# A change to a kernel

A Trainium2 kernel in raw Bass. Each change is traced through the code before it is run; then its result is given, and at the end why.

## The inputs

From the reference program:

~~~python
D_MODEL = 1024
BATCH = 1
SEQ = 256
DEPTH = 1
DEC_BATCH = 1
DEC_SEQ = 1024
PAST_LEN = 256
GRID_W = 64
D_MIX = D_MODEL
D_ATTN = D_MIX // 2
D_HYENA = D_MIX - D_ATTN
HEAD_DIM = 64
N_HEADS = D_ATTN // HEAD_DIM
WIN_ROWS = 8
WIN_COLS = 16
Q_COLS = 16
K_COLS = Q_COLS + WIN_COLS
Q_BLOCK = 128
HYENA_ORDER = 2
SHORT_CONV = 3
FILTER_EMB = 33
FILTER_BANDS = (FILTER_EMB - 1) // 2
FILTER_HIDDEN = 64
DECAY_TARGET = 1e-2
SHORT_DECAY_PCT = 0.3
LONG_DECAY_PCT = 1.5
MOD_SHIFT = 0.05
N_EXPERTS = 16
EC_FACTOR = 2
EXPERT_FF = 2816
N_MOD = 6
EPS = 1e-6
NEG_INF = -1e30
kernel_name = 'hybrid_natten_hyena_ec_diffusion_step'
_drawn_inputs = setup_inputs
def setup_inputs(seed: int = 0) -> dict:
    key = jax.random.key(seed)
    ks = jax.random.split(key, 32)
    d = D_MODEL
    c3 = 3 * D_HYENA
    def nrm(k, shape, scale):
        return scale * jax.random.normal(k, shape, jnp.float32)
    return {
        'x_prompt': nrm(ks[0], (BATCH, SEQ, d), 1.0),
        'x_sample': nrm(ks[1], (DEC_BATCH, DEC_SEQ, d), 1.0),
        'cache_k': nrm(ks[2], (DEC_BATCH, DEPTH, N_HEADS, PAST_LEN, HEAD_DIM), 1.0),
        'cache_v': nrm(ks[3], (DEC_BATCH, DEPTH, N_HEADS, PAST_LEN, HEAD_DIM), 1.0),
        'c': nrm(ks[4], (DEC_BATCH, d), 1.0),
        'c_ctx': nrm(ks[5], (d,), 1.0),
        'norm1_g': 1.0 + nrm(ks[6], (DEPTH, d), 0.01),
        'norm2_g': 1.0 + nrm(ks[7], (DEPTH, d), 0.01),
        'w_ada': nrm(ks[8], (DEPTH, d, N_MOD * d), 0.5 * d ** -0.5),
        'b_ada': nrm(ks[9], (DEPTH, N_MOD * d), 0.02),
        'w_in': nrm(ks[10], (DEPTH, d, 3 * D_ATTN + c3), d ** -0.5),
        'w_out': nrm(ks[11], (DEPTH, D_MIX, d), D_MIX ** -0.5),
        'out_g_attn': 1.0 + nrm(ks[12], (DEPTH, D_ATTN), 0.01),
        'out_g_hyena': 1.0 + nrm(ks[13], (DEPTH, D_HYENA), 0.01),
        'rpb': nrm(ks[14], (DEPTH, N_HEADS, 2 * WIN_ROWS - 1, 2 * WIN_COLS - 1), 0.5),
        'conv_w': nrm(ks[15], (DEPTH, SHORT_CONV, c3), SHORT_CONV ** -0.5),
        'conv_b': nrm(ks[16], (DEPTH, c3), 0.02),
        'filt_w1': nrm(ks[17], (DEPTH, FILTER_EMB, FILTER_HIDDEN), FILTER_EMB ** -0.5),
        'filt_b1': nrm(ks[18], (DEPTH, FILTER_HIDDEN), 0.5),
        'filt_w2': nrm(ks[19], (DEPTH, FILTER_HIDDEN, FILTER_HIDDEN), FILTER_HIDDEN ** -0.5),
        'filt_b2': nrm(ks[20], (DEPTH, FILTER_HIDDEN), 0.5),
        'filt_w3': nrm(ks[21], (DEPTH, FILTER_HIDDEN, 2 * HYENA_ORDER * D_HYENA), FILTER_HIDDEN ** -0.5),
        'filt_freq': 1.0 + nrm(ks[22], (DEPTH, FILTER_HIDDEN), 0.01),
        'hyena_bias': nrm(ks[23], (DEPTH, HYENA_ORDER, D_HYENA), 0.5),
        'w_router': nrm(ks[24], (DEPTH, d, N_EXPERTS), d ** -0.5),
        'w1': nrm(ks[25], (DEPTH, N_EXPERTS, d, EXPERT_FF), d ** -0.5),
        'w3': nrm(ks[26], (DEPTH, N_EXPERTS, d, EXPERT_FF), d ** -0.5),
        'w2': nrm(ks[27], (DEPTH, N_EXPERTS, EXPERT_FF, d), EXPERT_FF ** -0.5),
        'final_g': 1.0 + nrm(ks[28], (d,), 0.01),
    }
def setup_inputs(seed=0):
    import zlib
    import numpy as np
    out = dict(_drawn_inputs(seed))
    spreads = {}
    factors = {'norm1_g': 5.763,
     'norm2_g': 8.0,
     'out_g_attn': 8.0,
     'out_g_hyena': 8.0,
     'conv_b': 5.477,
     'filt_freq': 8.0,
     'final_g': 5.471}
    for name, (base, spread) in spreads.items():
        noise = np.random.default_rng([zlib.crc32(name.encode()), seed]).standard_normal(out[name].shape)
        drawn = base * np.exp(spread * noise) if base else spread * noise
        out[name] = __import__('jax').numpy.asarray(drawn.astype(out[name].dtype))
    for name, factor in factors.items():
        out[name] = (out[name] * factor).astype(out[name].dtype)
    return out
~~~

## The kernel

This version passes the check below. Parts that the changes do not touch are left out, as marked.

~~~python
from contextlib import ExitStack
import numpy as np
import concourse.bass as bass
from concourse import mybir
F32 = mybir.dt.float32
F32R = mybir.dt.float32r
U32 = mybir.dt.uint32
ALU = mybir.AluOpType
ACT = mybir.ActivationFunctionType
AX = mybir.AxisListType
D = 1024
KT = D // 128
TP, TS = 256, 1024
T = TP + TS
NTT = T // 128
DA = DH = 512
NH, HD = 8, 64
GW, WR, WC = 64, 8, 16
QC, KC = 16, 32
# ... lines 20 to 22 left out
NE, FF = 16, 2816
# ... lines 24 to 30 left out
NF = 20
# ... lines 32 to 40 left out
    def sb(self, name, shape, dt=F32):
        return self.stack.enter_context(self.nc.sbuf_tensor(f"{self.name}_{name}", shape, dt))
    def ps(self, name, shape, dt=F32):
        return self.stack.enter_context(self.nc.psum_tensor(f"{self.name}_{name}", shape, dt))
    def sem(self, name):
        self.sems.append(self.nc.alloc_semaphore(f"{self.name}_{name}"))
        return self.sems[-1]
    def block(self):
        return self.stack.enter_context(self.nc.Block())
class Chain:
    def __init__(self, eng, sem, base=0):
        self.eng, self.sem, self.n, self.base = eng, sem, 0, base
    def __call__(self, ins):
        ins.then_inc(self.sem, 1)
        self.n += 1
        self.eng.wait_ge(self.sem, self.base + self.n)
class Stream:
    def __init__(self, ph, nr, ns, used, per=1):
# ... lines 59 to 72 left out
    def split_hi(self, act, laps, base, c):
        act.wait_ge(self.landed[c % self.nr], (laps + c // self.nr) * 16 + 16)
        act.wait_ge(self.used, (base + c + 1) * self.per)
        act.activation(self.hi[:, c % self.ns, :], self.raw[:, c % self.nr, :], ACT.Copy).then_inc(self.hi_done, 1)
    def split_lo(self, dve, base, c):
        dve.wait_ge(self.hi_done, base + c + 1)
        dve.tensor_tensor(self.lo[:, c % self.ns, :], self.raw[:, c % self.nr, :],
                          self.hi[:, c % self.ns, :].bitcast(F32), ALU.subtract).then_inc(self.lo_done, 1)
    def ready(self, pe, base, c):
        pe.wait_ge(self.lo_done, base + c + 1 + self.nr)
    def tile(self, part, c, j, n=128):
        return part[:, c % self.ns, j * n:(j + 1) * n]
VD = NH * (HD + 1)
PRE = 6
QK_ORDER = [0, 4] + list(range(8, NF)) + [1, 5, 2, 6, 3, 7]
# ... lines 88 to 104 left out
def head_loads(eng, a, g, h, q, k, ck, sem):
    row = h * HD
    for half in (slice(0, 64), slice(64, 128)):
        eng.dma_start(q[half], g["QKH"][row:row + HD, :]).then_inc(sem, 16)
        eng.dma_start(k[half], g["QKH"][DA + row:DA + row + HD, :]).then_inc(sem, 16)
        eng.dma_start(ck[half], a["cache_kT"][row:row + HD, :]).then_inc(sem, 16)
def projection(nc, a, g, carry):
# ... lines 112 to 114 left out
    with Phase(nc, "proj") as ph:
# ... lines 116 to 121 left out
        vstage = ph.sb("vstage", [128, 2, NH, HD + 1])
# ... lines 123 to 144 left out
        def weights(c):
            return a["w_in"][NF + c] if c < NV else a["w_in"][QK_ORDER[c - NV]]
        def is_conv(m):
            return QK_ORDER[m] >= 8
# ... lines 149 to 152 left out
        def keys_stored(m):
            return 16 * sum(4 <= QK_ORDER[x] < 8 for x in range(m))
        def outputs(m, b):
# ... lines 156 to 162 left out
            if QK_ORDER[m] >= 4:
                return [(out[:, c0:c0 + w], src[:, 0:w])]
            pairs = []
            for x in range(w // 256):
                part, piece = src[:, x * 256:(x + 1) * 256], c0 // 256 + x
                if piece == 0:
                    pairs.append((out[:, 0:256], part))
                    continue
                half, r0 = (piece - 1) // 2, (piece - 1) % 2 * 4
                to = out[:, TP + half * 512:TP + half * 512 + 512].rearrange("d (j r c) -> d j r c", r=8, c=QC)
                pairs.append((to[:, :, r0:r0 + 4, :], part.rearrange("d (r j c) -> d j r c", r=4, c=QC)))
# ... lines 174 to 180 left out
        def _(sp):
# ... lines 182 to 190 left out
            for m in range(NF):
                if NV + NR + m < NV + NF:
                    st.load(sp, 0, NV + NR + m, weights(NV + NR + m))
                f = QK_ORDER[m]
                if is_conv(m):
                    sp.wait_ge(s_cv, 2 * convs(m) + 2)
                    for c0, c1 in ((0, TP), (TP, T)):
                        x0 = c0 + (1 if c0 else 0)
                        sp.dma_start(g["QKH"][f * 128:(f + 1) * 128, c0:c1],
                                     stage[m % 2][:, x0:x0 + c1 - c0]).then_inc(s_st[m % 2], 16)
# ... lines 201 to 210 left out
        def _(pool):
            for t in range(NTT):
# ... lines 213 to 215 left out
                if t < 2:
                    pool.dma_start(a["state_v"][t * 128:(t + 1) * 128, :].rearrange("p (h d) -> p h d", h=NH),
                                   vstage[:, t % 2, :, 0:HD]).then_inc(s_vsk[t], 16)
# ... lines 219 to 233 left out
        def _(act):
# ... lines 235 to 245 left out
            def modulate(q):
                t0, nt = GRP[q]
                c = 1 if q == 0 else 0
                for k in range(KT):
# ... lines 250 to 253 left out
                    act.activation(tmp[n % 2][:, 0:nt * 128], bank[n % 6][:, 0:nt * 128], ACT.Identity,
                                   bias=g["mod"][:, k, c:c + 1], scale=g["gmod"][:, c, k:k + 1]).then_inc(s_h, 1)
                    act.wait_ge(s_h, n + 1)
                    act.activation(hh[:, k, t0 * 128:(t0 + nt) * 128], tmp[n % 2][:, 0:nt * 128], ACT.Copy).then_inc(s_hh, 1)
# ... lines 258 to 267 left out
            for m in range(NF):
# ... lines 269 to 272 left out
                if is_conv(m) and convs(m):
                    act.wait_ge(s_cv, 2 * convs(m))
                if is_conv(m) and not convs(m):
                    act.wait_ge(s_edge, 1)
# ... lines 277 to 283 stand in the diff
                    if n == 0:
                        act.wait_ge(s_cw, 16)
                    act.wait_ge(s_eva, 2 * m + 2)
                    act.wait_ge(s_evd, m + 1)
                    act.wait_ge(s_st[m % 2], stored(m - 2))
                    act.wait_ge(s_sk, keys_stored(m))
                    act.activation(stage[m % 2], pad[:, 1:T + 2], ACT.Identity, bias=cw[:, n, 3:4],
                                   scale=cw[:, n, 1:2]).then_inc(s_mid, 1)
        @block.vector
        def _(dve):
            st.start_dve(dve)
            dve.memset(vstage[:, :, :, HD:HD + 1], 1.0).then_inc(s_one, 1)
            chain = Chain(dve, s_xs)
            def normed(q):
# ... lines 298 to 301 left out
                dve.reciprocal(r2[:, c], rr[:, c]).then_inc(s_r, 1)
# ... lines 303 to 309 left out
            def low(q):
                t0, nt = GRP[q]
                for k in range(KT):
                    n = q * KT + k
                    dve.wait_ge(s_hh, n + 1)
                    dve.tensor_tensor(hl[:, k, t0 * 128:(t0 + nt) * 128], tmp[n % 2][:, 0:nt * 128],
                                      hh[:, k, t0 * 128:(t0 + nt) * 128].bitcast(F32), ALU.subtract).then_inc(s_hl, 1)
            def v_out(t):
# ... lines 318 to 324 left out
                dve.tensor_copy(vstage[:, t % 2, :, 0:HD], bank[6 + t % 2][:].rearrange("p (h d) -> p h d", h=NH)).then_inc(s_vev, 1)
# ... lines 326 to 328 left out
            normed(2)
# ... lines 330 to 344 left out
            for m in range(NF):
                if m + 2 < NF:
                    st.split_lo(dve, 0, NV + m + 2)
                if m >= 2 and not is_conv(m):
                    dve.wait_ge(s_st[m % 2], stored(m - 2))
                    dve.wait_ge(s_sk, keys_stored(m - 1))
                if is_conv(m) and convs(m):
# ... lines 352 to 358 stand in the diff
                    dve.wait_ge(s_mid, x + 1)
                    out = stage[m % 2]
                    dve.scalar_tensor_tensor(out, pad[:, 0:T + 1], cw[:, n, 0:1], out, ALU.mult, ALU.add).then_inc(s_cv, 1)
                    dve.wait_ge(s_cv, 2 * x + 1)
                    dve.scalar_tensor_tensor(out, pad[:, 2:T + 3], cw[:, n, 2:3], out, ALU.mult, ALU.add).then_inc(s_cv, 1)
        @block.tensor
        def _(pe):
# ... lines 366 to 402 left out
            for m in range(NF):
                c = NV + m
                st.ready(pe, 0, c)
                for b, (c0, w) in enumerate(BLK):
# ... lines 407 to 415 left out
def rstd_vector(dve, chain, s_root, root, ss, out, tmp, n):
    chain(dve.tensor_scalar(out, ss, 1.0 / n, EPS, ALU.mult, ALU.add))
    dve.reciprocal(tmp, out).then_inc(s_root, 1)
# ... lines 419 to 427 left out
def attention(nc, a, g, carry):
    NT = NH * NTT
    HV = HD + 1
    with Phase(nc, "attn") as ph:
# ... lines 432 to 435 left out
        qs = ph.sb("qs", [128, 2, T], F32R)
        kh, kl = (ph.sb(n, [128, 2, T], F32R) for n in ("kh", "kl"))
        ckh, ckl = (ph.sb(n, [128, 2, NCTX], F32R) for n in ("ckh", "ckl"))
        vw = carry.vw
        vc, vp = ph.sb("vc", [128, 2, NH, HV]), ph.sb("vp", [128, 2, NH, HV])
        sw = ph.sb("sw", [128, 2, NWIN])
# ... lines 442 to 448 stand in the diff
        ss = g["ssa"]
        psw = ph.ps("psw", [128, 512])
        psc = [ph.ps(f"psc{b}", [128, 512]) for b in range(2)]
        ptw = [ph.ps(f"ptw{b}", [128, 512]) for b in range(2)]
        ptc = [ph.ps(f"ptc{b}", [128, 512]) for b in range(2)]
        po = ph.ps("po", [128, 512])
        s_one, s_vp = ph.sem("ones"), ph.sem("vp_landed")
        s_head = [ph.sem(f"head_landed{u}") for u in range(2)]
        s_kh, s_kl, s_qh, s_ql = ph.sem("keys_hi"), ph.sem("keys_lo"), ph.sem("queries_hi"), ph.sem("queries_lo")
# ... lines 458 to 464 stand in the diff
        TILES = [(h, t) for h in range(NH) for t in range(NTT)]
        def wins(n):
            return 0 if n < 0 else 8 * (n // NTT) + max(0, n % NTT - 1)
# ... lines 468 to 479 left out
        KP = [(0, T // 2), (T // 2, T)]
# ... lines 481 to 483 left out
        def _(sp):
            for c in range(2):
                sp.dma_start(vc[:, c, :, 0:HD], a["cache_v"][:, c, :].rearrange("p (h d) -> p h d", h=NH)).then_inc(s_vp, 16)
            sp.dma_start(vp[:].rearrange("p c h d -> p c (h d)"), g["V"][0:TP, :].rearrange("(c p) f -> p c f", p=128)).then_inc(s_vp, 16)
            for h in range(1, NH):
                u = h % 2
                if h >= 2:
                    sp.wait_ge(s_kl, 3 * (h - 1))
                    sp.wait_ge(s_ql, 2 * (h - 1))
# ... lines 493 to 496 left out
            sp.wait_ge(s_kl, 3 * (NH - 1))
            sp.wait_ge(s_ql, 2 * (NH - 1))
            sp.wait_ge(s_nm, NTT * (NH - 1))
            sp.dma_start(carry.u, g["QKH"][2 * DA:2 * DA + DH, :].rearrange("(c p) t -> p c t", p=128)).then_inc(carry.s_u, 16)
            sp.dma_start(carry.basis_p, a["basis_p"][0]).then_inc(carry.s_bp, 16)
            for c0, c1, n in ((0, TP + 512, 3), (TP + 512, T, 5)):
                sp.wait_ge(s_ata, n)
                sp.wait_ge(s_atd, n)
                sp.dma_start(g["MIXT"][:, c0:c1].rearrange("(f p) t -> p f t", p=128), at[:, :, c0:c1]).then_inc(s_out, 16)
            sp.wait_ge(s_out, 32)
        @block.gpsimd
        def _(pool):
            for h in range(NH):
                u = h % 2
                for x, (c0, c1) in enumerate(KP):
                    pool.wait_ge(s_kh, 3 * h + x + 1)
# ... lines 513 to 518 stand in the diff
                h, t = TILES[n]
                u = h % 2
                if t == 0:
                    pe.wait_ge(s_ql, 2 * h + 2)
                    pe.wait_ge(s_kl, 3 * h + 3)
                if n >= 2:
                    pe.wait_ge(s_expc, n - 1)
                qv = qs[:, u, t * 128:(t + 1) * 128]
                if t < 2:
                    for x, kx in enumerate((kh, kl)):
# ... lines 529 to 531 left out
                for x, kx in enumerate((ckh, ckl)):
# ... lines 533 to 535 left out
                for x, kx in enumerate((kh, kl)):
# ... lines 537 to 553 left out
                for c in range(3):
                    tr = pe.transpose(ptw[n % 2][:, c * 128:(c + 1) * 128], p[:, n % 2, c * 128:(c + 1) * 128], g["ident"][:])
                tr.then_inc(s_tw, 1)
            def values(n):
# ... lines 558 to 564 stand in the diff
                if n == 2:
                    pe.wait_ge(carry.s_vw, 256)
                ks = keys(t)
                for x, (col, v) in enumerate(ks):
                    if x == 2:
                        pe.wait_ge(s_ptw, wins(n))
                    vt = {"p": vp[:, v[1], h, :], "c": vc[:, v[1], h, :]}[v[0]] if v[0] != "w" \
                        else vw[:, v[1], v[2], h * HV:(h + 1) * HV]
# ... lines 573 to 579 stand in the diff
                    pe.wait_ge(s_expc, NT)
                for f in range(4):
                    tr = pe.transpose(at_bank(t)[:, f * 128:(f + 1) * 128], ar[:, t, f * 128:(f + 1) * 128], g["ident"][:])
                tr.then_inc(s_tr, 1)
            scores(0)
            for n in range(NT):
                if n + 1 < NT:
# ... lines 587 to 592 left out
            values(NT - 1)
# ... lines 594 to 600 left out
        def at_in(t):
            if t < 2:
                return at_bank(t)[:].rearrange("p (f t) -> p f t", f=4)
            return at_bank(t)[:].rearrange("p (f r c) -> p f r c", f=4, c=QC)
# ... lines 605 to 617 stand in the diff
                dve.wait_ge(s_s, n + 1)
                if n >= 2:
                    dve.wait_ge(s_expc, n - 1)
                    if wins(n - 2):
# ... lines 622 to 627 left out
                dve.tensor_tensor_reduce(sw[:, b, :], psw[:, 0:NWIN], bias[h % 2][:, t - 2, :], -1.0, nc0[:, b:b + 1],
                                         ALU.add, ALU.min, nm[:, b:b + 1]).then_inc(s_nm, 1)
            def copy_ctx(n):
                dve.wait_ge(s_tc, n + 1)
# ... lines 632 to 646 stand in the diff
                if n + 1 < NT:
# ... lines 648 to 659 stand in the diff
        def _(act):
            def keys_high(h, x):
                u = h % 2
                if x == 0:
# ... lines 664 to 666 left out
                if x < 2:
                    c0, c1 = KP[x]
                    act.activation(kh[:, u, c0:c1], k[u][:, c0:c1], ACT.Copy).then_inc(s_kh, 1)
                else:
                    act.activation(ckh[:, u, :], ck[u], ACT.Copy).then_inc(s_kh, 1)
# ... lines 672 to 678 stand in the diff
                if n >= 2:
                    act.wait_ge(s_tc, n - 1)
                act.activation(p[:, b, NWIN:], psc[b][:, 0:NCTX], ACT.Exp, bias=nm[:, b:b + 1]).then_inc(s_expc, 1)
                if is_win(n):
                    if wins(n - 2):
                        act.wait_ge(s_tw, wins(n - 2))
                    act.activation(p[:, b, 0:NWIN], sw[:, b, :], ACT.Exp, bias=nm[:, b:b + 1], scale=-1.0).then_inc(s_expw, 1)
            def copy_win(n):
                if is_win(n):
                    act.wait_ge(s_tw, wins(n))
                    if n >= 2:
# ... lines 690 to 696 stand in the diff
            for x in range(3):
                keys_high(0, x)
            for x in range(2):
                query_high(0, x)
            exps(0)
            for n in range(NT):
                h, t = TILES[n]
                copy_win(n)
                if n + 1 < NT:
                    exps(n + 1)
                if h + 1 < NH:
                    if t in (2, 3, 4):
# ... lines 709 to 720 stand in the diff
TWO_PI_LO = 1.0253131677018246e-11
MAGIC = 12582912.0
def filter_jobs(MT):
# ... lines 724 to 728 left out
ZP, ZM, ZS = 0, TP, TP + 4
ZN = TP + 4 + TS
def filters(nc, a, g, carry):
# ... lines 732 to 746 left out
    with Phase(nc, "filt") as ph:
# ... lines 748 to 758 left out
        AB = ph.sb("AB", [128, 4, DH])
# ... lines 760 to 778 left out
        rows48, rows16 = (flat[0:n, D + x * 256:D + (x + 1) * 256].rearrange("p (c n) -> p c n", c=2)
                          for x, n in enumerate((48, 16)))
# ... lines 781 to 833 left out
        def _(sp):
# ... lines 835 to 867 left out
            for x, s in enumerate("ps"):
# ... lines 869 to 879 left out
            for o in range(2):
                sp.dma_start(skip[:, o, :], a["hyena_bias"][o:o + 1, :].to_broadcast([128, DH])).then_inc(s_skip, 16)
# ... lines 882 to 1068 left out
        def _(act):
            act.wait_ge(s_cond, 16)
            act.activation(sc[:], cond[:], ACT.Silu).then_inc(s_silu, 1)
            for part, (rows, c0, c1) in enumerate(((64, ZP, ZS), (128, ZS, ZS + 512))):
                act.wait_ge(s_y, part + 1)
                act.activation(hid[0:rows, c0:c1], y[0:rows, c0:c1], ACT.Sin).then_inc(s_sin, 1)
            act.wait_ge(s_ws, 2)
            act.activation(W1[:], wsum, ACT.Copy).then_inc(s_wh, 1)
            act.activation(W2[64:128], wsum[64:128], ACT.Copy, scale=0.0).then_inc(s_wz, 1)
# ... lines 1078 to 1081 left out
            act.activation(hs[0:64, ZP:ZS], hid[0:64, ZP:ZS], ACT.Copy).then_inc(s_hh, 1)
# ... lines 1083 to 1087 left out
            for h in range(2):
                c0 = ZS + 512 * h
                act.wait_ge(s_sin, 4 + h)
                act.activation(hs[0:64, c0:c0 + 512], hid[0:64, c0:c0 + 512], ACT.Copy).then_inc(s_hh, 1)
            act.wait_ge(s_in, 16 * 9)
            act.activation(sgn[:], sgn_f[:], ACT.Copy).then_inc(s_sin, 1)
            def absolute(n):
                for s, out in enumerate((MA, MB[:])):
# ... lines 1096 to 1115 left out
            act.activation(mid_h[:], midf[:], ACT.Copy).then_inc(s_mh, 1)
# ... lines 1117 to 1123 left out
        def _(pool):
            pool.wait_ge(s_w3, 32)
            pool.tensor_tensor(wsum[:, :, 0, :], w3[:, 0], w3[:, 1], ALU.add).then_inc(s_ws, 1)
            pool.tensor_tensor(wsum[:, :, 1, :], w3[:, 1], w3[:, 0], ALU.subtract).then_inc(s_ws, 1)
            pool.wait_ge(s_wh, 1)
            pool.tensor_tensor(W2[0:64], wsum[0:64], W1[0:64].bitcast(F32), ALU.subtract).then_inc(s_wl, 1)
            for n in range(len(UNITS)):
                for s in range(2):
                    pool.wait_ge(s_AB, 2 * n + s + 1)
                    x = 2 * s
                    ins = pool.tensor_tensor(opnd[:, n, x, :], AB[:, x, :], AB[:, x + 1, :], ALU.subtract if s else ALU.add)
                    if s == 0:
                        ins = pool.tensor_tensor(opnd[:, n, 1, :], AB[:, 0, :], AB[:, 1, :], ALU.subtract)
                    ins.then_inc(s_pool, 1)
        @block.vector
        def _(dve):
# ... lines 1140 to 1144 left out
            def ada_out(n):
                dve.wait_ge(s_adm, n + 1)
                if n:
                    for c in range(2):
                        ins = dve.tensor_tensor(g["mod"][:, 2 * n - 2:2 * n, c], pa[:, 256 + c:260:2],
                                                bada[:, 2 * n - 2:2 * n], ALU.add)
                if n < NA:
                    ins = dve.tensor_copy(rows[:], pa[:, 0:256])
                ins.then_inc(s_ade, 1)
            ada = Ada(ada_out)
            def reduced(layer, part):
                np_, c0, c1 = ((64, ZP, ZS), (128, ZS, ZS + 512))[part]
                bank = pf[1 + layer if part else 0]
                yy, kx = y[0:np_, c0:c1], kk[0:np_, c0:c1]
                dve.wait_ge(s_h, 2 * layer + part + 1)
                if layer:
                    dve.wait_ge(s_sin, part + 1)
                else:
                    dve.wait_ge(s_h, 2)
                chain(dve.tensor_scalar(yy, bank[0:np_, 0:c1 - c0], fb[0:np_, layer:layer + 1], fb[0:np_, 2:3], ALU.add, ALU.mult))
                chain(dve.tensor_scalar(kx, yy, 1.0 / (2 * np.pi), MAGIC, ALU.mult, ALU.add))
                chain(dve.tensor_scalar(kx, kx, MAGIC, None, ALU.subtract))
# ... lines 1167 to 1169 left out
            def windowed(n):
                t = UNITS[n][1]
                for s in range(2):
# ... lines 1173 to 1180 left out
                    for m in range(2):
                        ins = dve.tensor_tensor(AB[:, 2 * s + m, :], pf[2 * s + m][:], win[:, n % 2, m, :], ALU.mult)
                    if t > 0:
                        ins.then_inc(s_AB, 1)
                if t <= 0:
                    chain(ins)
                    chain(dve.tensor_tensor(fix, AB[0:1, 0, :], AB[0:1, 2, :], ALU.subtract))
# ... lines 1188 to 1195 left out
            def inverse(gi):
# ... lines 1197 to 1199 left out
                dve.reciprocal(rn[:, gi, :], pn[:]).then_inc(s_rn, 1)
            def spectrum_out(o, q, j):
# ... lines 1202 to 1213 left out
                ins = dve.scalar_tensor_tensor(spec[:, n % 2, :], pk[n % 2][:], col, rn[:, 2 * o + q, :], ALU.mult, ALU.mult)
                if kind != "sin":
                    chain(ins)
                    ins = dve.scalar_tensor_tensor(spec[:, n % 2, :], skip[:, o, :], col, spec[:, n % 2, :], ALU.mult, ALU.add)
                ins.then_inc(s_ev, 1)
# ... lines 1219 to 1222 left out
            for x, (c0, c1) in enumerate(((ZP, ZS), (ZS, ZS + 512), (ZS + 512, ZN))):
                dve.wait_ge(s_hh, x + 1)
                dve.tensor_tensor(hs[64:128, c0:c1], hid[0:64, c0:c1], hs[0:64, c0:c1].bitcast(F32), ALU.subtract).then_inc(s_hl, 1)
# ... lines 1226 to 1236 left out
            for gi in range(4):
                dve.wait_ge(s_mm, gi + 1)
                for s in range(2):
                    ins = dve.tensor_tensor(midf[32 * gi:32 * gi + 1, s, :], pk[s][0:1, :], wmid[:, gi % 2, :], ALU.mult)
                ins.then_inc(s_mf, 1)
# ... lines 1242 to 1247 left out
            dve.tensor_tensor(mid_l[:], midf[:], mid_h[:].bitcast(F32), ALU.subtract).then_inc(s_ml, 1)
# ... lines 1249 to 1272 left out
            for j in range(NJ[1]):
# ... lines 1274 to 1276 left out
                if j == MOD_AT:
                    ada_out(NA)
                    dve.wait_ge(s_ade, NA + 1)
                    for c in range(2):
                        for x, (sc0, gn) in enumerate(((8, 0), (32, 8))):
                            ins = dve.scalar_tensor_tensor(g["gmod"][:, c, x * 8:(x + 1) * 8], g["mod"][:, sc0:sc0 + 8, c], 1.0,
                                                           g["gains"][:, gn:gn + 8], ALU.add, ALU.mult)
                    ins.then_inc(s_mod, 1)
# ... lines 1285 to 1288 left out
                if j == NJ[1] - 2:
                    dve.wait_ge(s_ss, NX)
                    xchain(dve.tensor_scalar(rr[:], ss[:], 1.0 / D, EPS, ALU.mult, ALU.add))
                    dve.reciprocal(r2[:], rr[:]).then_inc(s_xr, 1)
# ... lines 1293 to 1299 left out
def hyena(nc, a, g, carry):
# ... lines 1301 to 1304 left out
    with Phase(nc, "hy") as ph:
# ... lines 1306 to 1333 left out
        def tile(part, c, x, w=128):
            return table[:, c % NS, part, x * w:(x + 1) * w]
# ... lines 1336 to 1348 left out
        def gates(o, c0, c1):
            row = 2 * DA + (o + 1) * DH
            return g["QKH"][row:row + DH, c0:c1].rearrange("(c p) t -> p c t", p=128)
        @block.sync
        def _(sp):
# ... lines 1354 to 1362 left out
            for o in range(2):
                for j in range(STEPS):
                    load_k(o * STEPS + j)
                    if o == 0 and j == 2:
                        sp.wait_ge(s_ssc, 1)
                        sp.dma_start(g["SS"][0:2, :], sst[0:2, :]).then_inc(s_ss, 16)
                        for half in range(2):
                            to = g["SS"][2 + 4 * half:6 + 4 * half, :].rearrange("a b -> (a b)").rearrange("(r j c) -> j r c", j=4, c=QC)
                            sp.dma_start(to, sst[2 + 4 * half:6 + 4 * half, :].rearrange("j (r c) -> j r c", c=QC)).then_inc(s_ss, 16)
# ... lines 1372 to 1387 left out
        def _(pool):
# ... lines 1389 to 1393 left out
            def combine(n):
# ... lines 1395 to 1397 left out
                pool.tensor_tensor(q[:, 1, :], q[:, 1, :], pt[:, 1, :], ALU.subtract).then_inc(s_pool, 1)
# ... lines 1399 to 1414 left out
        def _(act):
            def high(o, j):
# ... lines 1417 to 1420 left out
                for x in range(2):
                    act.activation(Ph[:, x, j, :], pr[:, n % 2, x, :], ACT.Copy).then_inc(s_Ph, 1)
            act.wait_ge(s_sst, 1)
            act.activation(sst, bank[7][0:NTT, 0:128], ACT.Copy).then_inc(s_ssc, 1)
            for o in range(2):
                c0 = o * NC
                for q in range(2 * MT):
                    act.wait_ge(s_tr, o * 2 * MT + q + 1)
                    src = near(o, q) if q < MT else far(o, q - MT)
                    act.activation(uh[:, q // MT, q % MT, :], src[:], ACT.Copy).then_inc(s_uh, 1)
# ... lines 1431 to 1434 left out
                for x in range(2):
                    act.wait_ge(s_trp, 2 * o + x + 1)
                    act.wait_ge(s_pool, 2 * (o * STEPS + NJ))
                    act.activation(pt[:, x, :], near(o, x)[:], ACT.Copy).then_inc(s_up, 1)
                act.wait_ge(s_ip, o + 1)
                act.activation(pt[:, 0, :], near(o, 2)[:], ACT.Copy).then_inc(s_pcp, 1)
                act.wait_ge(s_step, used(o, 12))
                for ct in range(4):
                    act.activation(half(ct), far(o, ct)[:], ACT.Copy).then_inc(s_pc, 1)
            for c in range(4):
                act.wait_ge(s_wr[c % 2], 16 * (c // 2 + 1))
                act.activation(carry.wide[:, c * CH:(c + 1) * CH], carry.flex[:, c % 2 * CH:(c % 2 + 1) * CH], ACT.Copy,
                               scale=g["gains"][:, 16 + c:17 + c]).then_inc(s_wh, 1)
        @block.vector
        def _(dve):
            chain, pchain = Chain(dve, s_dve), Chain(dve, s_pdve)
            def fold_s(ct):
                up, down = u[:, ct, TP:TP + M], u[:, ct, T - 1:TP + M - 1:-1]
                dve.tensor_tensor(fold[:, ct, TP:TP + M], up, down, ALU.add)
                dve.tensor_tensor(fold[:, ct, TP + M:T], up, down, ALU.subtract).then_inc(s_fold, 1)
            def fold_p():
                up, down = u[:, :, 0:MP], u[:, :, TP - 1:MP - 1:-1]
                dve.tensor_tensor(fold[:, :, 0:MP], up, down, ALU.add)
                dve.tensor_tensor(fold[:, :, MP:TP], up, down, ALU.subtract).then_inc(s_foldp, 1)
# ... lines 1459 to 1470 left out
            def low(o, j):
                n = o * STEPS + j
                for x in range(2):
                    dve.wait_ge(s_Ph, 2 * (o * NJ + j) + x + 1)
                    dve.tensor_tensor(Pl[:, x, j, :], pr[:, n % 2, x, :], Ph[:, x, j, :].bitcast(F32),
                                      ALU.subtract).then_inc(s_Pl, 1)
            def out_p(o):
# ... lines 1478 to 1482 left out
                pchain(dve.tensor_tensor(u[:, :, TP - 1:MP - 1:-1], e, d, ALU.subtract))
                pchain(dve.tensor_tensor(u[:, :, 0:TP], u[:, :, 0:TP], fold[:, :, 0:TP], ALU.mult))
                dve.sem_inc(s_zp, 1)
            def out_s(o, ct):
# ... lines 1487 to 1495 left out
                chain(dve.tensor_tensor(u[:, ct, T - 1:TP + M - 1:-1], e, d, ALU.subtract))
                chain(dve.tensor_tensor(u[:, ct, TP:T], u[:, ct, TP:T], fold[:, ct, TP:T], ALU.mult))
            def w_low(c):
                dve.wait_ge(s_wh, c + 1)
                dve.scalar_tensor_tensor(carry.wide[:, (4 + c) * CH:(5 + c) * CH], carry.flex[:, c % 2 * CH:(c % 2 + 1) * CH],
                                         g["gains"][:, 16 + c:17 + c], carry.wide[:, c * CH:(c + 1) * CH].bitcast(F32),
                                         ALU.mult, ALU.subtract).then_inc(s_wl, 1)
# ... lines 1503 to 1506 left out
            for o in range(2):
                c0 = o * NC
                for q in range(2 * MT):
                    dve.wait_ge(s_uh, o * 2 * MT + q + 1)
                    src = near(o, q) if q < MT else far(o, q - MT)
                    dve.tensor_tensor(ul[:, q // MT, q % MT, :], src[:], uh[:, q // MT, q % MT, :].bitcast(F32),
                                      ALU.subtract).then_inc(s_ul, 1)
# ... lines 1514 to 1528 left out
                for ct in range(4):
# ... lines 1530 to 1532 left out
                    elif ct == 0:
                        w_low(0)
                        w_low(1)
                    elif ct < 3:
# ... lines 1537 to 1642 left out
def mix_and_route(nc, a, g, carry):
# ... lines 1644 to 1647 left out
    with Phase(nc, "mix") as ph:
# ... lines 1649 to 1668 left out
        for x, key in enumerate(ROWS):
# ... lines 1670 to 1672 left out
        s_ssa, s_dg, s_dgr, s_r, s_root, s_steps = ph.sem("sums_landed"), ph.sem("diagonal_mm"), ph.sem("diagonals"), \
            ph.sem("sums_inverted"), ph.sem("sum_roots"), ph.sem("sum_steps")
# ... lines 1675 to 1694 left out
        def unit_bank(n, part):
            return bank[2 * (n if n < START else n % 2) + part]
        def row(sp, key, sem):
            n, c = key
            src, c0 = (("MODR", 2 * D), ("GMODR", D), ("MODR", 3 * D))[n]
            sp.dma_start(rows[key], g[src][c:c + 1, c0:c0 + D].to_broadcast([128, D])).then_inc(sem, 16)
# ... lines 1701 to 1758 left out
        def _(act):
            def m_high(k):
                if k in (2, 3):
                    act.wait_ge(s_at, 32)
                act.activation(mh[:, k, :], mixed(k), ACT.Copy).then_inc(s_mh, 1)
            def w_high(c):
                act.wait_ge(s_w[c % 2], 16 * (c // 2 + 1))
                act.activation(wh2[:, c, :], wraw[:, c % 2, :], ACT.Copy, scale=g["gains"][:, 20 + c:21 + c]).then_inc(s_wh, 1)
            def a_scaled(i, b):
# ... lines 1768 to 1771 left out
                act.activation(tb[:, b * 512:b * 512 + 512], unit_bank(n, 0)[:], ACT.Copy, scale=d2[:, t:t + 1]).then_inc(s_ta, 1)
            def square(i):
                act.wait_ge(s_x1, i + 1)
                if i >= 3:
                    act.wait_ge(s_h2st[i % 3], 16 * (i // 3))
                else:
                    act.wait_ge(s_wl, 4)
                    act.wait_ge(s_ml, 8)
                act.activation(h2[i % 3], xb[i % 2], ACT.Square, accum_out=ss[:, i:i + 1]).then_inc(s_ss, 1)
# ... lines 1781 to 1783 left out
            def copies(i):
                for b in range(2):
# ... lines 1786 to 1790 left out
                    act.activation(wraw[:, 1, b * 512:b * 512 + 512], bank[4 + b][:], ACT.Copy).then_inc(s_xT, 1)
            def exps(x, i):
                t0, t1, p0 = BATCH[i]
                act.wait_ge(s_lm, x + 1)
                for t in range(t0, t1):
                    ins = act.activation(lg[:, t, :], lg[:, t, :], ACT.Exp, bias=lm[:, t:t + 1], accum_out=lsum[:, t:t + 1])
                ins.then_inc(s_ex, 1)
# ... lines 1798 to 1808 left out
            square(0)
            sqrt(0)
            for i in range(2, NTT):
                if i == 4:
                    copies(2)
                square(i - 1)
# ... lines 1815 to 1822 left out
            square(LAST)
# ... lines 1824 to 1827 left out
        def _(dve):
            chain, steps, pick = Chain(dve, s_dve), Chain(dve, s_steps), Chain(dve, s_pick)
            affT, val, idx = g["affT"], g["val"], g["idx"]
            def m_low(k):
                dve.wait_ge(s_mh, k + 1)
                dve.tensor_tensor(ml[:, k, :], mixed(k), mh[:, k, :].bitcast(F32), ALU.subtract).then_inc(s_ml, 1)
            def w_low(c):
                dve.wait_ge(s_wh, c + 1)
                dve.scalar_tensor_tensor(wl2[:, c, :], wraw[:, c % 2, :], g["gains"][:, 20 + c:21 + c], wh2[:, c, :].bitcast(F32),
                                         ALU.mult, ALU.subtract).then_inc(s_wl, 1)
# ... lines 1838 to 1843 left out
            def router():
                dve.wait_ge(s_wrl, 16)
                for c in range(2):
                    for k in range(KT):
                        dve.tensor_scalar(wg[:, c, k, :], wr[:, k, :], g["gmod"][:, c, 8 + k:9 + k], None, ALU.mult)
                        ins = dve.tensor_scalar(wsh[:, c, k, :], wr[:, k, :], g["mod"][:, 24 + k, c:c + 1], None, ALU.mult)
                ins.then_inc(s_wg, 1)
            def evict(i, b):
                n, t = 2 * i + b, ORD[i]
                dve.wait_ge(s_ta, n + 1)
                part = tb[:, b * 512:b * 512 + 512]
                dve.scalar_tensor_tensor(part, unit_bank(n, 1)[:], d2[:, NTT + t:NTT + t + 1], part,
# ... lines 1856 to 1861 left out
            def inverted(i):
                dve.wait_ge(s_ss, i + 1)
                c1 = slice(i, i + 1)
                chain(dve.tensor_scalar(rr[:, c1], ss[:, c1], 1.0 / D, EPS, ALU.mult, ALU.add))
                dve.reciprocal(r2[:, c1], rr[:, c1]).then_inc(s_rt, 1)
            def refined(i):
                c1 = slice(i, i + 1)
                dve.wait_ge(s_rt, 2 * i + 2)
                chain(dve.tensor_tensor(r2[:, c1], root[:, c1], root[:, c1], ALU.mult))
                chain(dve.tensor_tensor(r2[:, c1], r2[:, c1], rr[:, c1], ALU.mult))
                chain(dve.tensor_scalar(r2[:, c1], r2[:, c1], -0.5, 1.5, ALU.mult, ALU.add))
                chain(dve.tensor_tensor(rr[:, c1], root[:, c1], r2[:, c1], ALU.mult))
# ... lines 1874 to 1888 left out
            def affinities(x, i):
                t0, t1, p0 = BATCH[i]
                dve.wait_ge(s_ex, x + 1)
                chain(dve.reciprocal(linv[:, t0:t1], lsum[:, t0:t1]))
                for t in range(t0, t1):
                    ins = dve.tensor_scalar(g["aff"][:, t, :], lg[:, t, :], linv[:, t:t + 1], None, ALU.mult)
                ins.then_inc(s_aff, 1)
            def take(x, i):
                t0, t1, p0 = BATCH[i]
                dve.wait_ge(s_afT, x + 1)
                ins = dve.tensor_copy(affT[p0:p0 + NE, :], bank[7][0:NE, :])
                pick(ins)
# ... lines 1901 to 1915 left out
            dve.reciprocal(q2[:], d2[:]).then_inc(s_r, 1)
# ... lines 1917 to 1969 left out
        def _(pe):
# ... lines 1971 to 2032 left out
            for i in range(2, NTT):
# ... lines 2034 to 2042 left out
                elif i == 4:
                    transposes(2)
                    unit(8, [(3, lambda: logits(2))])
                elif i == 6:
                    unit(12, [(3, lambda: aff_transposes(0, 3))])
                elif i == 9:
# ... lines 2049 to 2057 left out
class Choice:
# ... lines 2059 to 2063 left out
    def on_tensor(self, pe):
# ... lines 2065 to 2068 left out
        for n, s in enumerate((self.low, self.iq, self.hv, self.vq)):
            tr = pe.transpose(self.pt[:, n * NE:(n + 1) * NE], s, g["ident"][0:NE, 0:NE])
        tr.then_inc(self.s_tr, 1)
    def on_vector(self, dve, s_ix):
# ... lines 2073 to 2091 left out
        chain(dve.tensor_tensor(self.low, self.low, self.high, ALU.subtract))
# ... lines 2093 to 2100 left out
def experts(nc, a, g):
# ... lines 2102 to 2115 left out
    with Phase(nc, "exp") as ph:
# ... lines 2117 to 2130 left out
        step, one = ph.sb("step", [1, 2 * NE + 2]), g["ident"][0:1, 0:1]
# ... lines 2132 to 2182 left out
        def split_hi(act, n):
            act.wait_ge(st.landed[n % st.nr], n // st.nr * 16 + 16)
            act.wait_ge(st.used, n + 1)
            act.activation(st.hi[:, n % st.ns, :], raw(n), ACT.Copy).then_inc(st.hi_done, 1)
        def split_lo(dve, n):
            dve.wait_ge(st.hi_done, n + 1)
            dve.tensor_tensor(st.lo[:, n % st.ns, :], raw(n), st.hi[:, n % st.ns, :].bitcast(F32), ALU.subtract).then_inc(st.lo_done, 1)
        @block.sync
        def _(sp):
# ... lines 2192 to 2200 left out
            def row_loads(whole, quarter, src, sem):
                sp.dma_start(whole, src(0, D)[0].to_broadcast([128, D])).then_inc(sem, 16)
                for q in range(NQ):
                    sp.dma_start(quarter[q * CAP_P:(q + 1) * CAP_P, :],
                                 src(q * DQ, DQ)[1].to_broadcast([CAP_P, DQ])).then_inc(sem, 16)
# ... lines 2206 to 2257 left out
        def _(act):
            def x_hi(n):
                for b, (part, src) in enumerate(x_parts(n)):
                    act.wait_ge(s_xtr, n * 3 + b + 1)
                    act.activation(part(0), src, ACT.Copy).then_inc(s_xhi, 1)
                act.wait_ge(s_xtr, n * 3 + 3)
                act.activation(*x_prompt(n), ACT.Copy).then_inc(s_xhi, 1)
# ... lines 2265 to 2273 left out
            def hid_hi(e, b):
                act.wait_ge(s_tr, e * NB + b + 1)
                part, src = hid_part(b)
                act.activation(part(0), src, ACT.Copy).then_inc(s_hh, 1)
                act.activation(*hid_prompt(b), ACT.Copy).then_inc(s_hp, 1)
# ... lines 2279 to 2320 left out
        def _(dve):
            def x_lo(n):
                for b, (part, src) in enumerate(x_parts(n)):
                    dve.wait_ge(s_xhi, n * 3 + b + 1)
                    dve.tensor_tensor(part(CAP_S), src, part(0).bitcast(F32), ALU.subtract).then_inc(s_xlo, 1)
# ... lines 2326 to 2334 left out
            def hid_lo(e, b):
                part, src = hid_part(b)
                dve.wait_ge(s_hh, e * NB + b + 1)
                dve.tensor_tensor(part(CAP_S), src, part(0).bitcast(F32), ALU.subtract).then_inc(s_hid, 1)
# ... lines 2339 to 2344 left out
            def rows_out(e):
# ... lines 2346 to 2351 left out
                for x in range(3):
                    ins = y_part(e, x)
                ins.then_inc(s_row, 1)
            bstep, lstep = Chain(dve, s_bstep), Chain(dve, s_lstep)
            def rstd_first(chain, rr, r2, s_root):
                chain(dve.tensor_scalar(rr, rr, 1.0 / D, EPS, ALU.mult, ALU.add))
                dve.reciprocal(r2, rr).then_inc(s_root, 1)
# ... lines 2359 to 2544 left out
    ph = b[None, :] * w[:, None]
# ... lines 2546 to 2655 left out
~~~

## The check

Each version is built for the chip and then run in the instruction-level simulator with its race detector on. The run must end, and the outputs must be finite and agree with the reference within bounds. A version can fail by a data race, a semaphore race, a deadlock, NaN or inf, wrong values, a read of memory that it has not written, or a refusal by the build. The simulator fills memory that was never written with NaN and refuses most reads of bytes that still belong to an earlier tile.

## Change 1, to the kernel above

~~~diff
--- before.py
+++ after.py
@@ -277,7 +277,7 @@
                 for b in (1, 2):
                     act.wait_ge(s_mm, M0 + m * 3 + b + 1)
                     for to, part in outputs(m, b):
-                        ins = act.activation(to, part, ACT.Copy)
+                        ins = act.activation(to, part, ACT.Copy, scale=HD ** -0.5 if QK_ORDER[m] < 4 else 1.0)
                     ins.then_inc(s_eva, 1)
                 if is_conv(m):
                     n = QK_ORDER[m] - 8
@@ -352,7 +352,10 @@
                     dve.wait_ge(s_cv, 2 * convs(m))
                 dve.wait_ge(s_mm, M0 + m * 3 + 1)
                 for to, part in outputs(m, 0):
-                    ins = dve.tensor_copy(to, part)
+                    if QK_ORDER[m] < 4:
+                        ins = dve.tensor_scalar(to, part, HD ** -0.5, None, ALU.mult)
+                    else:
+                        ins = dve.tensor_copy(to, part)
                 ins.then_inc(s_evd, 1)
                 if is_conv(m):
                     n, x = QK_ORDER[m] - 8, convs(m)
@@ -442,7 +445,8 @@
         p = ph.sb("p", [128, 2, NWIN + NCTX])
         pt = ph.sb("pt", [128, 2, NWIN + NCTX])
         nc0, nm = ph.sb("nc0", [128, 2]), ph.sb("nm", [128, 2])
-        li = ph.sb("li", [128, 2])
+        li = ph.sb("li", [128, NTT, NH])
+        raw_o = ph.sb("raw_o", [128, NTT, NH, HV])
         ar = ph.sb("ar", [128, NTT, DA])
         at = ph.sb("at", [128, 4, T])
         junk = ph.sb("junk", [128, DA])
@@ -458,7 +462,7 @@
         s_s, s_nc, s_nm = ph.sem("scores"), ph.sem("ctx_max"), ph.sem("max")
         s_expc, s_expw = ph.sem("exp_ctx"), ph.sem("exp_win")
         s_tc, s_tw, s_ptc, s_ptw = ph.sem("ctx_transposed"), ph.sem("win_transposed"), ph.sem("ctx_copied"), ph.sem("win_copied")
-        s_pv, s_li, s_norm = ph.sem("pv"), ph.sem("sum_inverted"), ph.sem("normed")
+        s_pv, s_po, s_li, s_norm = ph.sem("pv"), ph.sem("po_copied"), ph.sem("sums_inverted"), ph.sem("normed")
         s_ss = ph.sem("ss")
         s_tr, s_atd, s_ata, s_out = ph.sem("tr"), ph.sem("at_dve"), ph.sem("at_act"), ph.sem("out")
         block = ph.block()
@@ -513,6 +517,15 @@
                     pool.tensor_tensor(kl[:, u, c0:c1], k[u][:, c0:c1], kh[:, u, c0:c1].bitcast(F32), ALU.subtract).then_inc(s_kl, 1)
                 pool.wait_ge(s_kh, 3 * h + 3)
                 pool.tensor_tensor(ckl[:, u, :], ck[u], ckh[:, u, :].bitcast(F32), ALU.subtract).then_inc(s_kl, 1)
+                for x, (c0, c1) in enumerate(KP):
+                    pool.wait_ge(s_qh, 2 * h + x + 1)
+                    out = qs[64:128, u, c0:c1]
+                    pool.tensor_tensor(out, q[u][64:128, c0:c1], out.bitcast(F32), ALU.subtract).then_inc(s_ql, 1)
+            for t in range(NTT):
+                pool.wait_ge(s_li, t + 1)
+                pool.tensor_tensor(ar[:, t, :].rearrange("p (h d) -> p h d", h=NH), raw_o[:, t, :, 0:HD],
+                                   li[:, t, :].rearrange("p (h o) -> p h o", o=1).to_broadcast([128, NH, HD]),
+                                   ALU.mult).then_inc(s_norm, 1)
         @block.tensor
         def _(pe):
             def scores(n):
@@ -558,7 +571,7 @@
                 h, t = TILES[n]
                 pe.wait_ge(s_ptc, n + 1)
                 if n:
-                    pe.wait_ge(s_norm, n)
+                    pe.wait_ge(s_po, n)
                 if n == 0:
                     pe.wait_ge(s_vp, 48)
                     pe.wait_ge(s_one, 1)
@@ -573,7 +586,7 @@
                     mm = pe.matmul(po[:, 0:HV], pt[:, n % 2, col:col + 128], vt, start=(x == 0), stop=(x == len(ks) - 1))
                 mm.then_inc(s_pv, 1)
             def out_transposes(t):
-                pe.wait_ge(s_norm, NT - NTT + t + 1)
+                pe.wait_ge(s_norm, t + 1)
                 if t >= 3:
                     pe.wait_ge(s_atd if (t - 3) % 2 else s_ata, (t - 3) // 2 + 1)
                 else:
@@ -605,13 +618,6 @@
         @block.vector
         def _(dve):
             dve.memset(vc[:, :, :, HD:HV], 1.0).then_inc(s_one, 1)
-            def query_low(h, x):
-                u = h % 2
-                dve.wait_ge(s_qh, 2 * h + x + 1)
-                c0, c1 = KP[x]
-                out = qs[64:128, u, c0:c1]
-                dve.scalar_tensor_tensor(out, q[u][64:128, c0:c1], HD ** -0.5, out.bitcast(F32),
-                                         ALU.mult, ALU.subtract).then_inc(s_ql, 1)
             def add_max(n):
                 h, t = TILES[n]
                 b = n % 2
@@ -632,15 +638,13 @@
                 if n >= 2:
                     dve.wait_ge(s_pv, n - 1)
                 dve.tensor_copy(pt[:, n % 2, NWIN:], ptc[n % 2][:, 0:NCTX]).then_inc(s_ptc, 1)
-            def norm(n):
+            def copy_out(n):
                 h, t = TILES[n]
                 dve.wait_ge(s_pv, n + 1)
-                dve.reciprocal(li[:, n % 2:n % 2 + 1], po[:, HD:HV]).then_inc(s_li, 1)
-                dve.wait_ge(s_li, n + 1)
-                dve.tensor_scalar(ar[:, t, h * HD:(h + 1) * HD], po[:, 0:HD], li[:, n % 2:n % 2 + 1], None,
-                                  ALU.mult).then_inc(s_norm, 1)
-            for x in range(2):
-                query_low(0, x)
+                dve.tensor_copy(raw_o[:, t, h, :], po[:, 0:HV]).then_inc(s_po, 1)
+                if h == NH - 1:
+                    dve.wait_ge(s_po, n + 1)
+                    dve.reciprocal(li[:, t, :], raw_o[:, t, :, HD]).then_inc(s_li, 1)
             add_max(0)
             for n in range(NT):
                 h, t = TILES[n]
@@ -648,12 +652,10 @@
                     add_max(n + 1)
                 copy_ctx(n)
                 if n:
-                    norm(n - 1)
-                if h + 1 < NH and t in (6, 7):
-                    query_low(h + 1, t - 6)
+                    copy_out(n - 1)
             for t in range(1, NTT, 2):
                 if t == 5:
-                    norm(NT - 1)
+                    copy_out(NT - 1)
                 dve.wait_ge(s_tr, t + 1)
                 dve.tensor_copy(at_out(t), at_in(t)).then_inc(s_atd, 1)
         @block.scalar
@@ -672,7 +674,7 @@
             def query_high(h, x):
                 u = h % 2
                 c0, c1 = KP[x]
-                act.activation(qs[:, u, c0:c1], q[u][:, c0:c1], ACT.Copy, scale=HD ** -0.5).then_inc(s_qh, 1)
+                act.activation(qs[:, u, c0:c1], q[u][:, c0:c1], ACT.Copy).then_inc(s_qh, 1)
             def exps(n):
                 b = n % 2
                 act.wait_ge(s_nm, n + 1)
@@ -690,7 +692,7 @@
                         act.wait_ge(s_pv, n - 1)
                     act.activation(pt[:, n % 2, 0:NWIN], ptw[n % 2][:, 0:NWIN], ACT.Copy).then_inc(s_ptw, 1)
             def square(t):
-                act.wait_ge(s_norm, NT - NTT + t + 1)
+                act.wait_ge(s_norm, t + 1)
                 if t:
                     act.wait_ge(s_ss, t)
                 act.activation(junk[:], ar[:, t, :], ACT.Square, accum_out=ss[:, t:t + 1]).then_inc(s_ss, 1)
@@ -709,12 +711,12 @@
                         keys_high(h + 1, t - 2)
                     if t in (5, 6):
                         query_high(h + 1, t - 5)
-                elif t >= 2:
-                    square(t - 2)
+                elif t >= 3:
+                    square(t - 3)
             for t in range(0, NTT, 2):
                 act.wait_ge(s_tr, t + 1)
                 act.activation(at_out(t), at_in(t), ACT.Copy).then_inc(s_ata, 1)
-            for t in range(NTT - 2, NTT):
+            for t in range(NTT - 3, NTT):
                 square(t)
 TWO_PI_HI = 6.28125
 TWO_PI_MID = 0.0019353071693331003
~~~

### Trace

1. Hunks in order.
- 277: ACT eviction in `projection` gains `scale=HD ** -0.5` for `QK_ORDER[m] < 4`; `s_eva` unchanged.
- 352: DVE eviction uses `tensor_scalar` for those chunks; `s_evd` unchanged.
- 442: `li` becomes [128, 10, 8]; new `raw_o` [128, 10, 8, 65] fp32.
- 458: new semaphore `s_po`.
- 513: Pool gains the query low part (`s_qh`, `s_ql`, `qs[64:128]`) and the normalisation (`s_li`, `s_norm`, `ar`, `raw_o`, `li`).
- 558: `values` waits `s_po >= n` in place of `s_norm >= n`.
- 573: `out_transposes` waits `s_norm >= t + 1`.
- 605: `query_low` leaves DVE.
- 632, 648: `norm` becomes `copy_out` (`po`, `raw_o`, `li`, `s_po`, `s_li`).
- 672: `query_high` loses its scale.
- 690, 709: `square` waits `s_norm >= t + 1` and moves one trip later.

2. Scale. `HD ** -0.5` = 0.125, a power of two, so the product is exact. Chunks 0 to 3 cover QKH rows 0..511, the queries (`q[half]` reads rows `h*HD`); keys start at row `DA` = chunk 4. Blocks b = 1, 2 are scaled on ACT, b = 0 on DVE, all three under the same test. Both later scales (`query_high`, `query_low`) are removed, so the factor is applied once. Is the DVE operand legal? `tensor_scalar` has one PSUM input `part`, an immediate, and the same 4-D views the copy used. The state outputs come from keys and values, which keep scale 1.0.

3. Query low part on Pool. Removed with `query_low`: the wait `s_qh >= 2h + x + 1` and the increment of `s_ql`; both reappear on Pool with the same counts. h = 0: x = 0 waits 1, x = 1 waits 2, `s_ql` reaches 2, PE waits `s_ql >= 2`. h = 7: waits 15, 16; PE waits 16. Operands are SBUF, both inputs start at partition 64, output F32R as for the neighbouring `kl` write. Writer of `qs[:, u, c0:c1]` is ACT `query_high`, ordered by `s_qh`; it read `q[u]` on ACT after the head's landing wait in `keys_high` (lines left out). Reload of `q[u]`: `sp.wait_ge(s_ql, 2 * (h - 1))` at h = 2 needs 2, both Pool reads of head 0. Neighbours on Pool write `kl`, `ckl`, and the other column half of `qs`: disjoint bytes.

4. Does the longer Pool queue form a cycle? Head 1: `s_kh` 4, 5, 6 come from ACT at t = 2, 3, 4 of head 0, `s_qh` 3, 4 at t = 5, 6. Pool's order (three key waits, two query waits) equals ACT's issue order. PE needs `s_ql >= 4` at `scores(10)`, issued at trip 9. Beside the landing waits in `keys_high`, ACT reaches trip 6 needing only `s_nm`, `s_tc`, `s_tw`, `s_pv` of tiles up to 7, all before `scores(10)` on PE. No wait points backwards.

5. `po` bank. `values(n)` waits `s_po >= n`; `copy_out(n-1)` makes increment n after reading `po[:, 0:65]`. n = 1: waits 1, from `copy_out(0)`, which waits `s_pv >= 1`. n = 79: waits 79, from `copy_out(78)` in DVE trip 79. The reciprocal now reads `raw_o` in SBUF, so the copy is the only reader of the bank. On DVE `copy_ctx(n)` precedes `copy_out(n-1)`, and `values(n)` needs both; neither needs `values(n)`.

6. `raw_o` and `li`. Each `raw_o[:, t, h, :]` is written once, by `copy_out(10h + t)`, all 65 columns. The reciprocal for t reads `raw_o[:, t, :, 64]` for 8 heads after `dve.wait_ge(s_po, n + 1)`; at n = 70 that is 71, and only DVE increments `s_po`, so copies 0..70 have completed, including 0, 10, …, 60. That wait is the same-engine semaphore the Trainium skill page "VectorE: DVE Perf Modes" demands for a read after write. `s_li` counts 1..10 for n = 70..79. Pool waits `s_li >= t + 1`, which covers `li[:, t, :]` and, through the `s_po` wait ahead of it, `raw_o[:, t]`. Shapes: out [128, 8, 64], in0 [128, 8, 64], in1 [128, 8, 1] broadcast to [128, 8, 64]; all SBUF, partitions from dim 0. Each Pool multiply writes its own `ar[:, t]`.

7. `s_norm` now counts 1..10, from Pool alone. Printed waiters: `out_transposes(t)` and `square(t)`, both `t + 1`. Old count 70 + t + 1 marked `norm(70 + t)`; the new one marks the multiply after `copy_out(70 + t)`: the same point in each engine's order plus a Pool hop. Pool enters that loop after `s_ql` reaches 16, at ACT trip 66, before `s_li` starts.

8. Tail, tested for a cycle. DVE after trip 79: t = 1 waits `s_tr >= 2`, t = 3 waits `s_tr >= 4`, then `copy_out(79)` at t = 5. `out_transposes(0..2)` wait `s_norm` 1..3 and `s_expc >= 80`; `out_transposes(3)` waits `s_ata >= 1`, `s_norm >= 4` (from `copy_out(73)`, trip 74). `out_transposes(9)` waits `s_norm >= 10`, from `copy_out(79)`, which needs `s_pv >= 80` and DVE past `s_tr >= 4`; none of that needs transpose 9. Where `values(NT - 1)` stands among the transposes (lines 587 to 600) is left out; its `s_po >= 79` is met in DVE trip 79, ahead of any `s_tr` wait.

9. ACT squares. Trips t = 3..9 of head 7 issue `square(0..6)`; the final loop issues 7, 8, 9: ten in order, `s_ss` waits `t` consistent. At trip 73, `square(0)` waits `s_norm >= 1`, from `copy_out(70)` in DVE trip 71, needing `values(70)`, whose `exps(70)` ACT issued earlier. Trip 79: `square(6)` needs `copy_out(76)`. `square(9)` follows the `s_ata` copies and needs `copy_out(79)`, reached in step 8. Whether the next phase waits for `ss` is a left-out line; the last square is last on ACT as before.

10. Space. `raw_o` adds 10 × 8 × 65 × 4 = 20,800 bytes a partition, `li` 320 − 8 = 312; growth 21,112. Printed tiles: `qs`, `kh`, `kl` 10,240 each = 30,720; `ckh`, `ckl` 2,048 each (NCTX 256); `vc`, `vp` 4,160 each; `sw` about 3,072; `p`, `pt` about 5,120 each; `ar`, `at` 20,480 each; `junk` 2,048: near 99,500, with the growth 120,600. The skill page "SBUF — State Buffer" gives about 208 KiB usable. `q`, `k`, `ck`, `bias`, `carry.vw`, `carry.u`, the other carried tiles and `g` are left out, so the total cannot be formed.

11. Weighing. Counts agree for `s_ql`, `s_po`, `s_li`, `s_norm`, `s_ss`; no cycle and no unordered access shows in the printed lines. The riskiest new access is Pool's read of `raw_o[:, t]` and `li[:, t]`, closed by `pool.wait_ge(s_li, t + 1)` behind `dve.wait_ge(s_po, n + 1)`. Open: the 21 KB of growth against unseen allocations, a possible refusal at build, and second, the Pool reads of `q[u]` ordered only through ACT. The version is expected to pass.

Verdict before the run: it passes the check (chance of passing: 70 in 100).

### Result

The version failed with a data race.

~~~text
RaceCondition: Serialization hazard (Pool instruction with Q7 core 4 reading SBUF partitions 64-79 then Pool instruction with Q7 core 0 reading SBUF partitions 64-79): the earlier instruction is Pool instruction #76 and engine Pool is only synchronized with Pool instructions through #73 when the current instruction issues; two Q7 cores both reading, or both writing, the same 16 SBUF partitions at the same time can corrupt data and hang the Pool engine (seen on trn2 hardware). Make the Pool engine wait for the earlier instruction's completion before it issues the current one.
Earlier instruction:
I-4625 :  PL TensorTensor wait:S[attn_keys_hi]>=3 out=[dt.float32r@attn_ckl_set:[[512, 128], [1, 256]]] in=[dt.float32@carry_tiles_set+2560:[[6144, 128], [1, 256]], dt.float32@attn_ckh_set:[[512, 128], [1, 256]]] op=AluOpType.subtract  update:S[attn_keys_lo]++1
Current instruction:
I-4627 :  PL TensorTensor wait:S[attn_queries_hi]>=1 out=[dt.float32r@attn_qs_set+163840:[[2560, 64], [1, 640]]] in=[dt.float32@carry_tiles_set+393216:[[6144, 64], [1, 640]], dt.float32@attn_qs_set+163840:[[2560, 64], [1, 640]]] op=AluOpType.subtract  update:S[attn_queries_lo]++1
~~~

## Trying a fix

The message sets Pool's `ckl` subtract (#76, update `attn_keys_lo`) against the first query low part (wait `attn_queries_hi` >= 1). `ckl` covers 128 partitions, so Q7 core 4 serves 64-79. The query operands start at partition 64, and cores are counted from there, so core 0 serves 64-79. `s_qh` comes from ACT and says nothing about the completion of `ckl`, and Pool's queue order does not hold one core behind another. The hunk at 513 that put `qs[64:128]` on Pool set this off. The same slip stands at two more crossings: query parts of head h before `kl` of head h + 1, and head 7's query parts before the 128-partition multiply. A repair needs Pool to wait for its own completions at each change of start partition: `s_kl`, then `s_ql`. The existing counts suffice, and the query work stays on Pool.

~~~diff
--- before.py
+++ after.py
@@ -513,4 +513,5 @@
             for h in range(NH):
                 u = h % 2
+                pool.wait_ge(s_ql, 2 * h)
                 for x, (c0, c1) in enumerate(KP):
                     pool.wait_ge(s_kh, 3 * h + x + 1)
@@ -518,8 +519,10 @@
                 pool.wait_ge(s_kh, 3 * h + 3)
                 pool.tensor_tensor(ckl[:, u, :], ck[u], ckh[:, u, :].bitcast(F32), ALU.subtract).then_inc(s_kl, 1)
+                pool.wait_ge(s_kl, 3 * h + 3)
                 for x, (c0, c1) in enumerate(KP):
                     pool.wait_ge(s_qh, 2 * h + x + 1)
                     out = qs[64:128, u, c0:c1]
                     pool.tensor_tensor(out, q[u][64:128, c0:c1], out.bitcast(F32), ALU.subtract).then_inc(s_ql, 1)
+            pool.wait_ge(s_ql, 2 * NH)
             for t in range(NTT):
                 pool.wait_ge(s_li, t + 1)
~~~

Before head h's query parts all 3h + 3 key subtracts have completed; before its keys, all 2h earlier query parts; before the multiplies, all 16. Each wait counts increments of earlier Pool instructions only, so none can close a cycle, and no tile grows. Neighbours that keep one start partition keep one core mapping. The remaining risk is a later fault hidden by this early stop, likely in the broadcast multiply or the tail; the printed counts there agree. Chance of passing: 86 in 100.

The patched version passed the check.

The pass confirms that the version with all three waits is accepted; it was not run on a chip. The wait on `s_kl` cures the reported overlap and gives up any overlap of the key subtracts with the query parts behind them. The cause's "The same slip stands at two more crossings" is false: `scores` waits `s_ql >= 2 * h + 2` before the results that lead to the next keys or to `s_li`, so the two `s_ql` waits repeat existing order. The increment of `s_s` in `scores`, on which this order rests, stands in left-out lines. "A repair needs Pool to wait for its own completions at each change of start partition" is too strong for the same reason: a wait through another engine does as well, and only the `s_kl` wait adds order that was missing. The forecast's hidden fault did not show.

## Why change 1 failed

The rule comes from the message: two Q7 cores must not both read, or both write, the same 16 partitions at once, whatever the tensors. The Trainium skill page "GPSIMD Engine Reference" confirms that consecutive Pool instructions are no barrier between cores. Before the change, `kl` and `ckl` all spanned 128 partitions, so the mapping never changed along this loop. The message reports corruption and hangs on trn2.

The trace in hindsight. Step 3 went wrong: "Neighbours on Pool write `kl`, `ckl`, and the other column half of `qs`: disjoint bytes." The bytes are disjoint, but the step assumed that this is enough for adjacent Pool instructions and did not ask which Q7 core serves which partitions. It noted that "both inputs start at partition 64" and used that only for operand legality. A 64-partition instruction stood directly behind the 128-partition `ckl` one, with only `pool.wait_ge(s_qh, ...)` between them.

Steps 6 and 7 did not ask the same question at the step from the last `qs` subtraction to the first `ar` multiply. The words "Pool enters that loop after `s_ql` reaches 16" rest on no Pool wait in the failing version; the multiplies are ordered there because `s_li` follows `scores(70)`, which waits `s_ql >= 16`. Step 11 carried the error on: "no unordered access shows in the printed lines" is false for the `ckl` and `qs` pair.

Steps 9 and 10, the square counts and the byte sums, recount correctly. Neither open doubt of step 11, the space growth and the `q[u]` ordering through ACT, kept the patched version from passing, and the patch changes neither.

To carry over. When an instruction is moved onto Pool, compare the start partitions of its operands with those of the Pool instructions before and after it that may run at the same time, including across the loop edge. A different partition count alone does not change which core serves a partition. Where different starts make two cores both read, or both write, the same 16 partitions, look for a wait on the earlier instruction's completion count, direct or through another engine, even if the bytes are disjoint.
